# A change to a kernel

A Trainium2 kernel in raw Bass. Each change is traced through the code before it is run; then its result is given, and at the end why.

## The inputs

From the reference program:

~~~python
D_MODEL = 2048
BATCH = 1
SEQ = 256
DEPTH = 1
CTX_LEN = 256
GRID_W = 64
MIX_WIDTH = D_MODEL
MLSTM_HEAD_DIM = 128
MLSTM_HEADS = (MIX_WIDTH // 2) // MLSTM_HEAD_DIM
MLSTM_WIDTH = MLSTM_HEADS * MLSTM_HEAD_DIM
MLSTM_CHUNK = 128
DIFF_V_DIM = 128
DIFF_QK_DIM = DIFF_V_DIM // 2
DIFF_HEADS = (MIX_WIDTH - MLSTM_WIDTH) // DIFF_V_DIM
DIFF_WIDTH = DIFF_HEADS * DIFF_V_DIM
ROPE_FREQS = DIFF_QK_DIM // 4
ROPE_BASE = 10000.0
Q_BLOCK = 128
D_FF = 5632
CONV_W = 3
N_MOD = 6
EPS = 1e-6
OFF_MQ = 0
OFF_MK = MLSTM_WIDTH
OFF_MV = 2 * MLSTM_WIDTH
OFF_MO = 3 * MLSTM_WIDTH
OFF_MG = 4 * MLSTM_WIDTH
OFF_DQ = OFF_MG + 4 * MLSTM_HEADS
OFF_DK = OFF_DQ + DIFF_HEADS * 2 * DIFF_QK_DIM
OFF_DV = OFF_DK + DIFF_HEADS * 2 * DIFF_QK_DIM
IN_COLS = OFF_DV + DIFF_WIDTH
DEPTH_2 = 2
ROPE_THETA = 10000.0
GQA_HEADS = 8
GQA_KV_HEADS = 2
GQA_GROUP = GQA_HEADS // GQA_KV_HEADS
GQA_HEAD_DIM = 128
GQA_WIDTH = GQA_HEADS * GQA_HEAD_DIM
MLA_HEADS = 8
MLA_NOPE_DIM = 128
MLA_ROPE_DIM = 64
def setup_inputs(seed=0):
    out = dict(first_inputs(seed))
    for name, value in second_inputs(seed + 1).items():
        if name != "x":
            out[name + "_2"] = value
    return out
def setup_inputs(seed=0):
    import zlib
    import numpy as np
    out = dict(_drawn_inputs(seed))
    spreads = {}
    factors = {'g_pre_mix': 4.003,
     'g_post_mix': 3.4,
     'conv_qk_b': 8.0,
     'g_mlstm': 6.493,
     'lambda_q1': 8.0,
     'lambda_k1': 2.952,
     'lambda_q2': 2.944,
     'g_diff': 4.935,
     'g_pre_ffn': 2.818,
     'g_post_ffn': 3.78,
     'conv_ffn_b': 7.447,
     'ctx_2': 4.299,
     'b_ada_2': 8.0,
     'norm_g_2': 8.0,
     'q_gain_2': 8.0,
     'k_gain_2': 8.0,
     'cq_gain_2': 8.0,
     'ckv_gain_2': 8.0,
     'w_uq_2': 3.735,
     'final_g_2': 2.911}
    for name, (base, spread) in spreads.items():
        noise = np.random.default_rng([zlib.crc32(name.encode()), seed]).standard_normal(out[name].shape)
        drawn = base * np.exp(spread * noise) if base else spread * noise
        out[name] = __import__('jax').numpy.asarray(drawn.astype(out[name].dtype))
    for name, factor in factors.items():
        out[name] = (out[name] * factor).astype(out[name].dtype)
    return out
~~~

## The kernel

This version passes the check below. Parts that the changes do not touch are left out, as marked.

~~~python
import math
from contextlib import ExitStack
import numpy as np
import concourse.bass as bass
from concourse import mybir
F32 = mybir.dt.float32
F32R = mybir.dt.float32r
I32 = mybir.dt.int32
ACT = mybir.ActivationFunctionType
ALU = mybir.AluOpType
AX_X = mybir.AxisListType.X
P = 128
D = 2048
KT = D // P
LAT_TILES = (0, 1)
ALL_TILES = (0, 1, 2, 3)
CTX_TILES = (2, 3)
TOK = 4 * P
HEADS = 8
HD = 128
# ... lines 21 to 29 left out
SPLIT_SLOTS = 4
# ... lines 31 to 77 left out
    def __init__(self, kind, w, ktiles, col, width, tiles, lhs, act, dve, pe=None, pool=None, store=None):
        self.kind, self.w, self.ktiles, self.col, self.width = kind, w, ktiles, col, width
        self.tiles, self.lhs = tiles, lhs
# ... lines 81 to 97 left out
        self.order = list(range(self.n_units))
# ... lines 99 to 112 left out
        self.steps = steps
        self.hooks = hooks
# ... lines 115 to 118 left out
        self.early = 0
        self.ready = None
# ... lines 121 to 148 left out
def build(nc, A):
    ctx = ExitStack()
    with ctx:
# ... lines 152 to 236 left out
        lat_lo = sem("lat_lo")
# ... lines 238 to 276 left out
        a_out = sem("a_out")
# ... lines 278 to 290 left out
        order = {"act": act_order, "dve": dve_order, "pool": pool_order}
        def chain(eng, who, ins):
            counts[who] += 1
            ins.then_inc(order[who], 1)
            eng.wait_ge(order[who], counts[who])
        x_spill = nc.dram_tensor("x_spill", [2 * P, D], F32, kind="Internal").ap()
        xc_spill = nc.dram_tensor("xc_spill", [2 * P, D], F32, kind="Internal").ap()
        gate_rows = nc.dram_tensor("gate_rows", [5, D], F32, kind="Internal").ap()
# ... lines 299 to 307 stand in the diff
        acc_turned = [0, 0]
        def number_units(steps):
            for g, j in steps:
                g.slots.append(counted["slot"])
                landings[counted["slot"] % RAW_SLOTS] += 16 if g.pick is None else 16 * UNIT_K
# ... lines 313 to 334 left out
        def gemms(mains, sums=(), lead=8, tail=3, rest=4, side=None, first=None, then=None, start=(), hooks=None, hosts=None, prev=(), fill=0, ready=None, late=None, needs=None):
# ... lines 336 to 350 left out
            steps, place_of = list(start), []
# ... lines 352 to 356 left out
            for i, m in enumerate(sums):
# ... lines 358 to 363 left out
                n = mains.index(alone[at][0]) if at < len(alone) else len(mains) - 1
# ... lines 365 to 371 left out
                first_at = steps.index((m, 0))
# ... lines 373 to 384 left out
            phase.ready = ready
            if fill:
                program[-1][2].fill_next = (phase, fill)
            program.append(("gemms", None, phase))
# ... lines 389 to 408 left out
        def head_norms(dve, parts, stats, scratch, after=None):
# ... lines 410 to 412 left out
            for x, _ in parts:
# ... lines 414 to 416 left out
                yield
                chain(dve, "dve", dve.reduce_sum(ms[:, at_:at_ + n], sq, AX_X))
                chain(dve, "dve", dve.tensor_scalar(ms[:, at_:at_ + n], ms[:, at_:at_ + n], 1.0 / d, None, ALU.mult))
                yield
# ... lines 421 to 424 left out
            yield
            at_ = 0
            for x, gain in parts:
                for h in range(x.shape[1]):
# ... lines 429 to 434 left out
                    if h % 4 == 3:
                        yield
                at_ += x.shape[1]
            chain(dve, "dve", last)
            yield
        def rope_parts(x, n, half, cos, sin, s1, s2):
# ... lines 441 to 452 left out
            def join(dve):
# ... lines 454 to 490 left out
        V_GMIX, V_GFFN, V_NORM = 64, 80, (96, 112)
# ... lines 492 to 533 left out
        stage(early={"act": s0_act_loads}, pool=s0_pool, pe=s0_pe, act=s0_act, dve=s0_dve)
        neg_lam = lam[:, 5:6]
        tc = {"pe": 5, "act": 3, "dve": 6, "pool": 0}
        def step(who, n=1):
# ... lines 538 to 540 left out
        def mod_groups(w, b, pair, vecs):
            out = []
            for q in range(D // 512):
                for blk, vec in vecs:
# ... lines 545 to 564 left out
                    def dve(e, g, i=i, vec=vec, q=q):
                        e.wait_ge(mod_out, i + 1)
                        turned = banks[g.bank + 1][:, :].rearrange("p (k r) -> p k r", r=P)
# ... lines 568 to 578 left out
        def sum_groups(w, b, pair, blk, vec=None, both=0, row=None, gain=None):
            out = []
            for half in range(D // FMA_W):
# ... lines 582 to 588 left out
                turned = max(acc_used[a] for a in mine)
# ... lines 590 to 594 left out
                def pool(e, mine=mine, turned=turned, zeroed=zeroed, col=col, row0=row0, half=half):
                    if turned:
                        e.wait_ge(sum_out, turned)
# ... lines 598 to 658 left out
                def dve(e, g, mine=mine, half=half, row0=row0):
# ... lines 660 to 672 left out
                    ready = row0 if gain is None else row0 + 2
                    if ready:
                        e.wait_ge(rows_stored, 16 * ready)
# ... lines 676 to 700 left out
        fill = {}
        n_seen = {"k": KT, "sq": 1, "res": 0}
        def join_hooks(steps, parts):
            hooks = {"pe": {}, "act": {}, "dve": {}, "pool": {}}
            for who, at, what in parts(lambda g, j: steps.index((g, j))):
                hooks[who].setdefault(at, []).append(what)
            return hooks
        def norm_join(group0, X, nt, z, tmp, hi, lo, gain, v_shift, v_scale, pre, late, spin):
            kb = n_seen["k"]
            n_seen["k"] += KT
# ... lines 711 to 713 left out
            zb = n_seen["z"] = n_seen.get("z", -KT // 2) + KT // 2
            def scale_dve(q):
                def dve(e):
                    if q >= 2:
                        e.wait_ge(norm_tr, kb + 2 * q - 2)
                    for t in range(nt):
                        last = e.tensor_scalar(z[:, q % 2, t, :], X[:, t, 2 * P * q:2 * P * q + 2 * P], tiny[:, 56 + t:57 + t], None, ALU.mult)
# ... lines 721 to 732 left out
            def spin_pe(e):
                before = group0.banks_from
                e.wait_ge(evac_act, before.number + 1)
                e.wait_ge(evac_dve, before.number + 1)
                for _ in range(spin):
                    e.matmul(banks[group0.bank + 3][:, :], ident, cst[:, 0:512], start=True, stop=True)
# ... lines 739 to 748 left out
            scales = n_seen["scale"] = n_seen.get("scale", 0) + 1
# ... lines 750 to 761 left out
            def cast_pool(q):
                def pool(e):
                    k = 2 * q + 1
                    e.wait_ge(norm_aff, kb + k + 1)
                    e.tensor_copy(hi[:, k, 0:w], tmp[:, k % 4, 0:w]).then_inc(norm_hi, 1)
                return pool
            def split_dve(q):
                def dve(e):
                    for k in (2 * q, 2 * q + 1):
                        if k % 2:
                            e.wait_ge(norm_hi, (kb + k + 1) // 2)
                        else:
                            e.wait_ge(norm_aff, kb + k + 1)
                            chain(e, "dve", e.tensor_copy(hi[:, k, 0:w], tmp[:, k % 4, 0:w]))
                        e.tensor_tensor(lo[:, k, 0:w], tmp[:, k % 4, 0:w], hi[:, k, 0:w].bitcast(F32),
                                        ALU.subtract).then_inc(norm_split, 1)
                return dve
            def hooks(steps):
                def parts(at):
                    yield "act", 0, pre["act"]
                    yield "dve", 0, first_dve
                    yield "pool", 0, pre["pool"]
                    yield "pe", 0, spin_pe
                    for q in range(KT // 2):
                        yield "pe", at(group0, max(q - 1, 0)), turn_pe(q)
                        later = 0 if q < 2 else at(group0, 7) + 1 if q == 7 else at(group0, q + 1)
                        yield "act", later, affine_act(q)
                        yield "pool", later, cast_pool(q)
                        yield "dve", later, split_dve(q)
                        if q + 2 < KT // 2:
                            yield "dve", later, scale_dve(q + 2)
                return join_hooks(steps, parts)
            def ready(e, k):
                e.wait_ge(norm_split, kb + k + 1)
            return hooks, ready
        def turn_piece(X, tiles, k, hi, lo, scale):
            n = n_seen["lat"] = n_seen.get("lat", 0) + 1
            w = P * len(tiles)
            def pe(e, bank):
                e.wait_ge(lat_lo, n - 1)
                for t in range(len(tiles)):
                    mm = e.transpose(bank[:, P * t:P * t + P], X[:, t, P * k:P * k + P], ident)
                mm.then_inc(lat_tr, 1)
            def act(e, bank):
                e.wait_ge(lat_tr, n)
                e.activation(hi[:, k, 0:w], bank[:, 0:w], ACT.Copy, scale=vecT[:, scale + k:scale + k + 1]).then_inc(lat_hi, 1)
            def dve(e, bank):
                e.wait_ge(lat_hi, n)
                e.scalar_tensor_tensor(lo[:, k, 0:w], bank[:, 0:w], vecT[:, scale + k:scale + k + 1],
                                       hi[:, k, 0:w].bitcast(F32), ALU.mult, ALU.subtract).then_inc(lat_lo, 1)
            return pe, act, dve
        def rows_piece(X, hi, lo):
            n = n_seen["lat"] = n_seen.get("lat", 0) + 1
            def pe(e, bank):
                e.wait_ge(lat_lo, n - 1)
                for t in range(4):
                    mm = e.transpose(bank[:, P * t:P * t + P], X[:, t, :], ident)
                mm.then_inc(lat_tr, 1)
            def act(e, bank):
                e.wait_ge(lat_tr, n)
                e.activation(hi[:, :], bank[:, :], ACT.Copy).then_inc(lat_hi, 1)
            def dve(e, bank):
# ... lines 824 to 830 stand in the diff
            b0 = 4 - 4 * (counted["main"] % 2)
            w = P * nt
            def turn_pe(q):
# ... lines 834 to 839 stand in the diff
                            e.wait_ge(cat_lo_done, base + i - 3)
                        for t in range(nt):
                            mm = e.transpose(banks[b0 + i % 4][:, P * t:P * t + P], X[:, t, P * k:P * k + P], ident)
                        mm.then_inc(cat_tr, 1)
                return pe
            def hi_act(q):
                def act(e):
                    for i in (2 * q, 2 * q + 1):
                        e.wait_ge(cat_tr, base + i + 1)
                        e.activation(hi[:, 2 * order[q] + i % 2, 0:w], banks[b0 + i % 4][:, 0:w], ACT.Copy).then_inc(cat_hi_done, 1)
                return act
            def lo_dve(q):
                def dve(e):
                    for i in (2 * q, 2 * q + 1):
                        k = 2 * order[q] + i % 2
                        e.wait_ge(cat_hi_done, base + i + 1)
                        e.tensor_tensor(lo[:, k, 0:w], banks[b0 + i % 4][:, 0:w], hi[:, k, 0:w].bitcast(F32),
                                        ALU.subtract).then_inc(cat_lo_done, 1)
                return dve
            def hooks(steps):
                def parts(at):
                    for q in range(KT // 2):
                        yield "pe", at(group0, max(q - 2, 0)), turn_pe(q)
                        later = at(group0, 7) + 1 if q == 7 else at(group0, q + 1)
                        yield "act", later, hi_act(q)
                        yield "dve", later, lo_dve(q)
                    if more is not None:
                        yield from more(at)
                return join_hooks(steps, parts)
            def ready(e, k):
                e.wait_ge(cat_lo_done, base + k + 1)
            def turned(e):
                e.wait_ge(cat_tr, base + KT)
            return hooks, ready, turned
        def act_copies(dst, func=ACT.Copy):
            def act(e, g):
                for j, t in enumerate(g.tiles):
# ... lines 877 to 880 left out
        def dve_copies(dst):
            def dve(e, g):
                for j, t in enumerate(g.tiles):
# ... lines 884 to 887 left out
        def proj(w, ktiles, col, width, tiles, lhs, dst):
            return Group("A", w, ktiles, col, width, tiles, lhs, act_copies(dst), dve_copies(dst))
        def proj_act(w, ktiles, col, width, tiles, lhs, dst):
            def act(e, g):
                for j, t in enumerate(g.tiles):
# ... lines 893 to 896 left out
            return Group("A", w, ktiles, col, width, tiles, lhs, act, dve)
        a_items, a_heads, a_kheads = [0], [0], [0]
        def attention(nheads, qtiles, key_tiles, comps, scale, q_of, k_of, v_of, out_of, bufs, group=1, pool=None, extra={}, ahead=0, probs_free=None):
# ... lines 900 to 902 left out
            N = len(items)
            ib, hb, kb = a_items[0], a_heads[0], a_kheads[0]
            a_items[0] += N
# ... lines 906 to 913 left out
            if C == 2:
                q_bank, k_bank, scores_banks, turned, products = banks[7], banks[1], ((2, 3), (4, 5)), (0, 0), (6, 6)
            else:
                q_bank, k_bank, scores_banks, turned, products = banks[0], banks[1], ((2,), (3,)), (4, 5), (6, 7)
# ... lines 918 to 932 left out
            def pe_scores(e, i):
                h, n = items[i]
                gi = ib + i
# ... lines 936 to 945 left out
            def pe_turn(e, i):
                gi = ib + i
# ... lines 948 to 950 left out
                for j in range(nk):
                    mm = e.transpose(banks[turned[i % 2]][:, P * j:P * j + P], Pb[:, i % 2, 0, P * j:P * j + P], ident)
                mm.then_inc(a_tr, 1)
            def pe_pv(e, i):
                h, n = items[i]
                gi = ib + i
                e.wait_ge(a_trcopy, gi + 1)
                if i >= lag:
                    e.wait_ge(a_out, gi - lag + 1)
# ... lines 960 to 963 left out
            def pe(e):
                for s in range(-3, N + 1):
                    if s in extra:
                        e.wait_ge(a_kcopy, kidx(items[min(s + 2, N - 1)][0]) + 1)
                        extra[s][0](e, k_bank)
                    if 0 <= s + 3 < N and items[s + 3][1] == 0:
                        pe_prep(e, items[s + 3][0])
                    if 0 <= s + 2 < N:
                        pe_scores(e, s + 2)
                    if 0 <= s < N:
# ... lines 974 to 976 left out
            def act_kcopy(e, h):
                e.wait_ge(a_prep, hb + h + 1)
                if h >= 2 * group:
                    e.wait_ge(a_scores, ib + (h - group) * nq)
# ... lines 981 to 995 left out
            def act_trcopy(e, i):
# ... lines 997 to 1000 left out
                e.activation(PT[:, i % 2, 0:keys], banks[turned[i % 2]][:, 0:keys], ACT.Copy).then_inc(a_trcopy, 1)
# ... lines 1002 to 1014 left out
            def dve_qcopy(e, h):
                e.wait_ge(a_prep, hb + h + 1)
                if h >= 2:
                    e.wait_ge(a_scores, ib + (h - 1) * nq)
                last = e.tensor_scalar(qT[:, h % 2, 0:nq * P], q_bank[:, 0:nq * P], scale, None, ALU.mult)
                last.then_inc(a_qcopy, 1)
            def dve_max(e, i):
                e.wait_ge(a_scores, ib + i + 1)
                if i >= 4:
                    e.wait_ge(a_out, ib + i - 3)
# ... lines 1025 to 1027 left out
            def dve_probs(e, i):
                e.wait_ge(a_exp, ib + i + 1)
# ... lines 1030 to 1036 left out
            def dve_out(e, i):
                h, n = items[i]
                e.wait_ge(a_pv, ib + i + 1)
                e.wait_ge(a_probs, ib + i + 1)
                o = out_of(h, qtiles[n])
                e.tensor_scalar(o, banks[products[i % 2]][:, 0:P], stat(i, 0, 2), None, ALU.mult).then_inc(a_out, 1)
            def dve(e):
                for s in range(-3, N + 1):
                    if 0 <= s + 3 < N and items[s + 3][1] == 0:
# ... lines 1046 to 1048 left out
                    if 0 <= s + 2 < N:
                        dve_max(e, s + 2)
                    if 0 <= s + 1 < N:
                        dve_probs(e, s + 1)
                    if 0 <= s - 1 < N:
                        dve_out(e, s - 1)
                    for n in range(ahead):
                        if s == N - 2 * (ahead - n) + 1:
                            fill["dve"](e, n)
            stage(fill=ahead, pe=pe, act=act, dve=dve, pool=pool or (lambda e: None))
        a_splits = [0]
        def queries_nope_rope(q_bank, nq, qn, qr_of, q_hi, q_lo, qr, k_hi, k_lo, kr_hi, kr_lo):
            ib, hb, sb = a_items[0], a_heads[0], a_splits[0]
            w = nq * P
            n_qr = n_seen["a_qr"] = n_seen.get("a_qr", 0) + 1
# ... lines 1064 to 1069 left out
            def act(e, h):
                if h >= 2:
                    e.wait_ge(a_scores, ib + (h - 1) * nq)
# ... lines 1073 to 1100 left out
        def queries_grouped(q_bank, k_bank, nq, q_of, k_of, scale, q_hi, q_lo, k_hi, k_lo, k_free):
            ib, hb, sb = a_items[0], a_heads[0], a_splits[0]
            khb = n_seen.setdefault("khi", 0)
            a_kheads[0] += HEADS // 4
            n_seen["khi"] += HEADS // 4
            w = nq * P
            def pe(e, h):
                if h % 4 == 0:
                    if h > 0:
                        e.wait_ge(lat_lo, k_free)
# ... lines 1111 to 1117 left out
            def act(e, h):
# ... lines 1119 to 1121 left out
                if h >= 2:
                    e.wait_ge(a_scores, ib + (h - 1) * nq)
# ... lines 1124 to 1136 left out
        def layer_attention(entry, qtiles, keys_of, queries, v_of, out_of, bufs, gates, gate_col, gates_out, extra={}, ahead=0, probs_free=None):
            prep_pe, prep_act, prep_dve, scores, _ = queries
            free, last_group, last_sum = entry
# ... lines 1140 to 1142 left out
            N = len(items)
            ib, hb, kb = a_items[0], a_heads[0], a_kheads[0]
            a_items[0] += N
            a_heads[0] += HEADS
            a_splits[0] += HEADS
            score_banks, turned, products = (free, free + 1), (4 - free, 5 - free), (6 - free, 7 - free)
            extra_bank = banks[free + 3]
            lead = 4 if nq == 2 else 6
            gb = n_seen.setdefault("gate_heads", 0)
            n_seen["gate_heads"] += HEADS // 2
            def pool(e):
                if last_sum is not None:
# ... lines 1155 to 1162 stand in the diff
            def span_of(i):
                tiles = keys_of(qtiles[items[i][1]])
                return tiles, slice(P * tiles[0], P * tiles[-1] + P), P * len(tiles)
            def new_head(s):
                return 0 <= s + lead < N and items[s + lead][1] == 0
            def pe_scores(e, i):
# ... lines 1169 to 1173 left out
                if i >= 2:
                    e.wait_ge(a_exp, ib + i - 1)
                scores(e, banks[score_banks[i % 2]][:, 0:keys], h, slice(P * n, P * n + P), c).then_inc(a_scores, 1)
            def pe_turn(e, i):
                e.wait_ge(a_exp, ib + i + 1)
# ... lines 1179 to 1181 left out
                if i >= 2:
                    e.wait_ge(a_trcopy, ib + i - 1)
                for j in range(len(span_of(i)[0])):
                    mm = e.transpose(banks[turned[i % 2]][:, P * j:P * j + P], Pb[:, i % 2, P * j:P * j + P], ident)
                mm.then_inc(a_tr, 1)
            def pe_pv(e, i):
                tiles = span_of(i)[0]
                e.wait_ge(a_trcopy, ib + i + 1)
                if i >= 2:
                    e.wait_ge(a_out, ib + i - 1)
                for j, t in enumerate(tiles):
                    mm = e.matmul(banks[products[i % 2]][:, 0:P], PT[:, i % 2, P * j:P * j + P], v_of(items[i][0], t),
                                  start=j == 0, stop=j == len(tiles) - 1)
                mm.then_inc(a_pv, 1)
            def pe(e):
                for s in range(-lead, N + 1):
# ... lines 1198 to 1202 left out
                    if 0 <= s + 2 < N:
# ... lines 1204 to 1206 left out
                    if 0 <= s < N:
                        pe_turn(e, s)
                    if 0 <= s - 1 < N:
# ... lines 1210 to 1213 left out
            def act_exp(e, i):
                keys = span_of(i)[2]
                e.wait_ge(a_max, ib + i + 1)
                if i == 0 and probs_free is not None:
                    e.wait_ge(*probs_free)
                if i >= 2:
                    e.wait_ge(a_tr, ib + i - 1)
                e.activation(Pb[:, i % 2, 0:keys], banks[score_banks[i % 2]][:, 0:keys], ACT.Exp,
                             bias=stat(i, 0), accum_out=stat(i, 1)).then_inc(a_exp, 1)
            def act_trcopy(e, i):
                keys = span_of(i)[2]
                e.wait_ge(a_tr, ib + i + 1)
                if i >= 2:
                    e.wait_ge(a_pv, ib + i - 1)
                e.activation(PT[:, i % 2, 0:keys], banks[turned[i % 2]][:, 0:keys], ACT.Copy).then_inc(a_trcopy, 1)
            def act(e):
                for s in range(-lead, N + 1):
                    if 0 <= s + 1 < N:
# ... lines 1232 to 1234 left out
                    if 0 <= s < N:
# ... lines 1236 to 1238 left out
                    for n in range(ahead):
                        if s == N - 2 * (ahead - n):
                            fill["act"](e, n)
            def dve_max(e, i):
                e.wait_ge(a_scores, ib + i + 1)
                if i >= 4:
                    e.wait_ge(a_out, ib + i - 3)
                e.reduce_max(stat(i, 0), banks[score_banks[i % 2]][:, 0:span_of(i)[2]], AX_X, negate=True).then_inc(a_max, 1)
            def dve_sums(e, i):
                e.wait_ge(a_exp, ib + i + 1)
                e.reciprocal(stat(i, 2), stat(i, 1)).then_inc(a_probs, 1)
            def dve_out(e, i):
# ... lines 1251 to 1255 left out
                e.wait_ge(a_pv, ib + i + 1)
                e.wait_ge(a_probs, ib + i + 1)
                e.scalar_tensor_tensor(o, product, stat(i, 2), gates[:, h % 2, n, :], ALU.mult, ALU.mult).then_inc(a_out, 1)
            def dve(e):
                for s in range(-lead, N + 1):
                    if s in extra:
                        extra[s][2](e, extra_bank)
                    if 0 <= s + 2 < N:
                        dve_max(e, s + 2)
                    if 0 <= s + 1 < N:
                        dve_sums(e, s + 1)
                    if 0 <= s - 1 < N:
                        dve_out(e, s - 1)
                    if new_head(s) and s > -lead:
                        prep_dve(e, items[s + lead][0])
# ... lines 1271 to 1277 stand in the diff
        mods = mod_groups(w_mod, b_mod, 0, [(0, 0), (1, 1)])
        w_ada, b_ada = A["w_ada_2"], A["b_ada_2"]
        sums_mix = sum_groups(w_mod, b_mod, 0, 2, row=0, gain=A["g_post_mix"][0])
        rows_mix = n_rows[0]
# ... lines 1282 to 1377 left out
        gs = []
        for q in range(2):
            gs.append(proj(w_in, KT, OFF_DQ + 512 * q, 512, LAT_TILES, lhs1,
                           lambda t, q=q: o1[:, t, 1024 + 512 * q:1536 + 512 * q]))
        for q in range(2):
            gs.append(proj(w_in, KT, OFF_DK + 512 * q, 512, ALL_TILES, lhs1, lambda t, q=q: dk[:, t, 512 * q:512 * q + 512]))
        for q in range(2):
            gs.append(proj(w_in, KT, OFF_DV + 512 * q, 512, ALL_TILES, lhs1, lambda t, q=q: dv[:, t, 512 * q:512 * q + 512]))
        rs1 = place("b1_rs1", [P, 1024], W0 + 48 * KB)
        rs2 = place("b1_rs2", [P, 1024], W0 + 52 * KB)
        dq0, dq1, dk0, dk1 = gs[0:4]
        dk_group = dk1
        def drope_dve(e):
            e.wait_ge(evac_act, dk_group.number + 1)
            e.wait_ge(evac_dve, dk_group.number + 1)
            for src in (o1[:, :, 1024:2048], dk[:, :, :]):
                for t in LAT_TILES:
# ... lines 1395 to 1405 left out
                    yield
                    chain(e, "dve", e.tensor_tensor(x3, x3, cosv.unsqueeze(1).broadcast_to([P, 16, 64]), ALU.mult))
                    yield
                    chain(e, "dve", e.tensor_tensor(src[:, t, :], src[:, t, :], rs1[:, :], ALU.add))
        def rows_out(e):
            e.wait_ge(rows_stored, 16 * rows_mix)
        whole = lambda g: [(g, j) for j in range(g.n_units)]
# ... lines 1413 to 1424 left out
        hooks = {"pe": {}, "act": {}, "dve": {}, "pool": {}}
        def hook(hooks, who, at, what):
            hooks[who].setdefault(at, []).append(what)
# ... lines 1428 to 1942 left out
        stage(fill=SPLIT_SLOTS, pe=m_pe, act=m_act, pool=m_pool, dve=m_dve)
# ... lines 1944 to 1980 left out
        def residual(last_group, u, X, out, junk, need, ctx_done=None):
# ... lines 1982 to 2048 left out
        def up_group(j, half, conv):
# ... lines 2050 to 2066 left out
            def turned(e):
# ... lines 2068 to 2112 left out
        gs = []
# ... lines 2114 to 2168 left out
        def layer(l, RA, RB, X, pre_norm, prev, late):
            last = l == 1
            tag = f"l{l}"
            qt = LAT_TILES if last else ALL_TILES
            nq = len(qt)
            hi = place(tag + "_hT_hi", [P, KT, TOK], RA, F32R)
            lo = place(tag + "_hT_lo", [P, KT, TOK], RA + 32 * KB, F32R)
# ... lines 2176 to 2222 left out
            gs = [Group("A", w, KT, 1024, 512, ALL_TILES, lhs, kv_act, kv_dve)]
# ... lines 2224 to 2230 left out
            for i, (c, dcol) in enumerate(((1536, 0), (2048, 512), (3648, 1024), (4160, 1536))):
                n = n_gst[0]
                n_gst[0] += 1
                def g_act(e, g, i=i, n=n):
                    if n >= 2:
                        e.wait_ge(g_stored[n % 2], 16 * (n // 2))
                    for j, t in enumerate(g.tiles):
# ... lines 2238 to 2246 left out
                gs.append(Group("A", w, KT, c, 512, qt, lhs, g_act, g_dve, store=g_pool))
# ... lines 2248 to 2258 left out
            q_group, kr_group = gs[2], gs[5]
            for g in gs[0:-1]:
# ... lines 2261 to 2264 left out
            join, ready_norm = norm_join(gs[0], X, 4, z, tmp, hi, lo, V_NORM[l], 6 + 3 * l, 7 + 3 * l,
                                         dict(pre_norm, pool=norm_pool), late, 4 if last else 7)
            rs_now = n_seen["rs"] = n_seen.get("rs", 0) + 1
            scaled_now = n_seen["scaled"] = n_seen.get("scaled", 0) + nl
# ... lines 2269 to 2306 left out
            def in_hooks(steps):
                hooks = join(steps)
                hook(hooks, "dve", main_units(steps, 1, q_group), heads_rsqrt)
                hook(hooks, "dve", main_units(steps, 2, q_group), heads_rsqrt_rest)
                qh = [q[:, t, :].rearrange("p (n d) -> p n d", d=HD) for t in qt]
                kh = [k[:, t, :].rearrange("p (n d) -> p n d", d=HD) for t in range(4)]
                qs = [(qh[t][:, h, :], y_h[:, 8 * t + h:8 * t + h + 1]) for t in qt for h in range(8)]
# ... lines 2314 to 2331 left out
            gemms(gs, sums_g0 + sums_l1[0] if not last else sums_g1, then=gates_stored,
                  hosts=None if last else [(5, 15), (26, 17), (45, 14), (63, 12)],
                  hooks=in_hooks, ready=ready_norm, prev=prev, fill=3, late=late)
            kr_hi = place(tag + "_kr_hi", [P, TOK], RB + 60 * KB, F32R)
            kr_lo = place(tag + "_kr_lo", [P, TOK], RB + 62 * KB, F32R)
            pieces = [turn_piece(cq, qt, k_, cqT_hi, cqT_lo, V_CQ[l]) for k_ in range(4)]
# ... lines 2338 to 2340 left out
            keys_of = lambda t: ALL_TILES if t in LAT_TILES else CTX_TILES
# ... lines 2342 to 2345 left out
            in_last, in_before, in_phase = gs[-1], gs[-2], program[-1][2]
            in_sum = sums_g1[-1] if last else sums_l1[0][-1]
            free = 4 - in_last.bank
            queries = queries_grouped(banks[free + 2], banks[free + 3], nq, lambda h, n: q[:, n, HD * h:HD * h + HD],
                                      lambda hk, t: k[:, t, HD * hk:HD * hk + HD], HD ** -0.5, *gbufs, n_seen["lat"] - (len(pieces) if last else 0))
            g_prep_pe, g_prep_act, g_prep_dve = queries[0:3]
            n_heads = n_seen["heads_done"] = n_seen.get("heads_done", 0) + 1
# ... lines 2353 to 2360 left out
            def first_head_dve(e):
                e.wait_ge(unit_used, in_last.units[-1] + 1)
                g_prep_dve(e, 0)
            def exp_table(e):
                chain(e, "act", e.activation(tiny[:, 126:127], tiny[:, 127:128], ACT.Exp))
            hook(in_phase.hooks, "pe", in_phase.steps.index((in_last, 4)), first_head_pe)
# ... lines 2367 to 2373 stand in the diff
                            gates, 0, (g_stored[1], 16 * (n_gst_now // 2 - 1)), extra={FIRST + n: p for n, p in enumerate(pieces)}, ahead=3)
            k_hi = place(tag + "_k_hi", [P, HEADS, TOK], RB, F32R)
            k_lo = place(tag + "_k_lo", [P, HEADS, TOK], RB + 16 * KB, F32R)
            qn = place(tag + "_qn", [P, HEADS, P * nq], RB + 32 * KB)
            qr_dup = [o[:, t, 1024:2048].rearrange("p (h c d) -> p h c d", c=2, d=64) for t in range(nq)]
# ... lines 2379 to 2382 left out
            def q_nope(h0):
# ... lines 2384 to 2389 left out
                g = Group("B", A["w_uq_2"][l], 4, 0, 512, qt, (cqT_hi, cqT_lo), act, dve)
                g.pick = (192, 0, HD, h0, 4)
                return g
            def q_rope():
                def act(e, g):
                    for j, t in enumerate(g.tiles):
# ... lines 2396 to 2403 left out
                g = Group("A", A["w_uq_2"][l], 4, 0, 512, qt, (cqT_hi, cqT_lo), act, dve)
                g.pick = (192, HD, 64, 0, HEADS)
                return g
            def k_nope(h0):
                kn = n_seen["k_nope"] = n_seen.get("k_nope", 0) + 4
# ... lines 2409 to 2423 left out
            def v_part(h0, how):
                g = how(A["w_ukv_2"][l], 4, 0, 512, ALL_TILES, (ckT_hi, ckT_lo), lambda t: vm[:, t, HD * h0:HD * h0 + 512])
                g.pick = (256, HD, HD, h0, 4)
                return g
            gs = [q_nope(0), q_nope(4), q_rope(), k_nope(0), k_nope(4), v_part(0, proj), v_part(4, proj)]
            uq_group = gs[2]
            for g in gs[0:6]:
# ... lines 2431 to 2433 left out
            def qr_hooks(steps):
# ... lines 2435 to 2438 left out
                    x_ = qr_dup[t][:, :, 0, :]
                    parts += rope_parts(x_, HEADS, 32, cst[:, c:c + 32], cst[:, c + 32:c + 64], sc1[:, :], sc2[:, :])
                    parts.append(lambda e, t=t: chain(e, "dve", e.tensor_copy(qr_dup[t][:, :, 1, :], qr_dup[t][:, :, 0, :])))
                parts.append(lambda e: e.sem_inc(rope_done, 1))
# ... lines 2443 to 2449 stand in the diff
                  place(tag + "_mqr", [P, 2, TOK], RB + 56 * KB, F32R))
            mbufs = (place(tag + "_mP", [P, 2, TOK], T + 8 * KB), place(tag + "_mPT", [P, 2, TOK], T + 12 * KB))
            up_last, up_before, up_phase = gs[-1], gs[-2], program[-1][2]
            free = 4 - up_last.bank
            queries = queries_nope_rope(banks[free + 2], nq, qn, lambda h, n: o[:, n, 1024 + HD * h:1024 + HD * h + HD], *mq, k_hi, k_lo, kr_hi, kr_lo)
            m_prep_pe = queries[0]
            first_rope_act, first_nope_act, first_rope_dve, first_nope_dve = queries[4]
# ... lines 2457 to 2459 left out
                e.wait_ge(evac_dve, up_before.number + 1)
                m_prep_pe(e, 0)
            def products_done(e):
                e.wait_ge(unit_used, up_last.units[-1] + 1)
# ... lines 2464 to 2470 stand in the diff
            c_hi = place(tag + "_cat_hi", [P, KT, P * nq], RB, F32R)
            c_lo = place(tag + "_cat_lo", [P, KT, P * nq], RB + 8 * KB * nq, F32R)
            gate = place(tag + "_gate", [P, 1 if last else 2, D], RA + 32 * KB)
            n_gate = 1 if last else 2
# ... lines 2475 to 2478 left out
            def res_pool(e):
                load_gate(e)
                turned(e)
# ... lines 2482 to 2490 left out
            n_res = n_seen.setdefault("out", 0)
            n_seen["out"] += 4 * nq
            def res_act(i):
                def act(e, g):
                    for j, t in enumerate(g.tiles):
# ... lines 2496 to 2500 left out
            def res_dve(i):
                def dve(e, g):
# ... lines 2503 to 2506 left out
                    for j, t in enumerate(g.tiles):
# ... lines 2508 to 2542 left out
                return dve
            gs = [Group("A", A["w_out_2"][l], KT, 512 * i, 512, qt, (c_hi, c_lo), last_act if last and i == 3 else res_act(i),
                        last_dve if last and i == 3 else res_dve(i)) for i in range(4)]
            if last:
# ... lines 2547 to 2554 stand in the diff
                e.wait_ge(evac_act, out_group.number + 1)
                chain(e, "dve", e.reduce_sum(tiny[:, 112:112 + nq], tiny[:, 0:4 * nq].rearrange("p (t i) -> p t i", i=4), AX_X))
                rsqrt(e, tiny[:, 112:112 + nq], tiny[:, 56:56 + nq], tiny[:, 64:64 + nq], 1.0 / D)
            if not last:
                sums_l1[1][1].late = True
                for g in gs[0:3]:
                    g.leave_units = 3
                gemms(gs, sums_l1[1], hosts=[(2, 12), (18, 13)], hooks=join, ready=ready_cat)
# ... lines 2563 to 2566 left out
                return Xr, dict(act=lambda e: None, dve=sums_in, pool=spill), gs[2:4]
            def fin_hooks(steps):
                hooks = join(steps)
                for i in range(3):
                    hook(hooks, "dve", main_units(steps, 2, gs[i]), final(i))
                return hooks
            gemms(gs, [], lead=6, hooks=fin_hooks, ready=ready_cat)
# ... lines 2574 to 2580 left out
        def split_early(e, phase, split, n):
            for g, j in phase.steps[:n]:
                split(e, g, j)
            phase.early = n
        def split_and_leave(e, who, phase, split, leave, side=None):
            work = None
            hooks = phase.hooks.get(who, {})
            for at, (g, j) in enumerate(phase.steps + [(None, 0)]):
                for piece in phase.ahead_of_leaves[who] if g is None else ():
# ... lines 2590 to 2592 left out
                for m in phase.row_leaves.get(at, []) if who == "dve" else ():
                    m.copy_rows(e, m)
                for done in phase.leaves[who].get(at, []):
# ... lines 2596 to 2600 left out
                if g is not None and at >= phase.early:
# ... lines 2602 to 2607 left out
        def barrier(e, who, n, wait=True):
            if who == "pool":
                e.sem_inc(stage_done, 1)
            else:
                e.drain().then_inc(stage_done, 1)
            if wait:
                e.wait_ge(stage_done, 4 * n)
        def walk(e, who, do_gemms, split=None):
            n_bar = 0
            pending = False
            for at, (kind, how, what) in enumerate(program):
                if kind == "gemms":
# ... lines 2620 to 2626 stand in the diff
                    pending = False
                    if ready is not None:
                        phase = program[at + 1][2]
                        phase.ready = ready
                        fill[who] = lambda e, phase=phase: split_early(e, phase, split, AHEAD)
                    if ahead:
                        phase = program[at + 1][2]
                        phase.early = ahead
                        fill[who] = lambda e, n, phase=phase: split(e, *phase.steps[n])
                    if early is not None and who in early:
# ... lines 2637 to 2644 stand in the diff
            for phase in [what for kind, _, what in program if kind == "gemms"]:
                for g, j in phase.steps:
                    s = g.slots[j]
                    if s == 3:
                        for t in range(4):
# ... lines 2650 to 2658 left out
                    r = slice(UNIT_K * P * g.order[j], UNIT_K * P * (g.order[j] + 1))
# ... lines 2660 to 2749 left out
        def pe_unit(e, g, j, ready=None, tiles=None):
# ... lines 2751 to 2755 left out
            hi, lo = slot(w_hi[u % SPLIT_SLOTS], g.width), slot(w_lo[u % SPLIT_SLOTS], g.width)
            for kk in range(UNIT_K):
                k = UNIT_K * g.order[j] + kk
                first, last = UNIT_K * j + kk == 0, UNIT_K * j + kk == g.ktiles - 1
                if ready is not None:
                    ready(e, UNIT_K * j + kk)
                if g.kind == "A":
                    xh, xl = g.lhs
                    for q, t in enumerate(g.tiles):
                        if tiles is not None and t not in tiles:
# ... lines 2766 to 2768 left out
                        e.matmul(o, xh[:, k, tok], hi[:, kk, :], start=first, stop=False)
                        e.matmul(o, xh[:, k, tok], lo[:, kk, :], start=False, stop=False)
                        mm = e.matmul(o, xl[:, k, tok], hi[:, kk, :], start=False, stop=last)
                else:
                    xh, xl = g.lhs
                    n = P * len(g.tiles)
                    for q in range((g.width + P - 1) // P):
# ... lines 2776 to 2778 left out
                        e.matmul(o, hi[:, kk, c], xh[:, k, 0:n], start=first, stop=False)
# ... lines 2780 to 2790 left out
        def _(pe):
# ... lines 2792 to 2810 left out
            def do(e, phase):
                hooks = phase.hooks.get("pe", {})
                held = []
# ... lines 2814 to 2855 left out
~~~

## The check

Each version is built for the chip and then run in the instruction-level simulator with its race detector on. The run must end, and the outputs must be finite and agree with the reference within bounds. A version can fail by a data race, a semaphore race, a deadlock, NaN or inf, wrong values, a read of memory that it has not written, or a refusal by the build. The simulator fills memory that was never written with NaN and refuses most reads of bytes that still belong to an earlier tile.

## Change 1, to the kernel above

~~~diff
--- before.py
+++ after.py
@@ -299,9 +299,9 @@
         g_spill = nc.dram_tensor("g_spill", [TOK, 2 * HEADS * HD], F32, kind="Internal").ap()
         program = []
         stage_count = [0]
-        def stage(early=None, ready=None, fill=0, joined=False, **engines):
+        def stage(early=None, ready=None, fill=0, joined=False, runs_on=False, **engines):
             stage_count[0] += 1
-            program.append(("stage", (early, ready, fill, joined), engines))
+            program.append(("stage", (early, ready, fill, joined, runs_on), engines))
         counted = {"main": 0, "slot": 0, "unit": 0, "fma": 0, "sum": 0, "group": 0, "mod": 0, "plain": 0, "rows": 0}
         slot_free = []
         landings = [0] * RAW_SLOTS
@@ -824,7 +824,7 @@
                 e.wait_ge(lat_hi, n)
                 e.tensor_tensor(lo[:, :], bank[:, :], hi[:, :].bitcast(F32), ALU.subtract).then_inc(lat_lo, 1)
             return pe, act, dve
-        def turn_join(group0, X, tiles, hi, lo, order, held=0, more=None):
+        def turn_join(group0, X, tiles, hi, lo, order, held=0, more=None, rows_out=0):
             base = n_seen.setdefault("cat", 0)
             n_seen["cat"] += KT
             nt = len(tiles)
@@ -834,6 +834,8 @@
                 def pe(e):
                     if held and order[q] < held:
                         e.wait_ge(mix_done, 1)
+                    if rows_out and q == 1:
+                        e.wait_ge(a_out, rows_out)
                     for i in (2 * q, 2 * q + 1):
                         k = 2 * order[q] + i % 2
                         if i >= 4:
@@ -1155,8 +1157,7 @@
                     e.wait_ge(sum_out, last_sum.number + 1)
                 e.wait_ge(*gates_out)
                 for h in range(HEADS):
-                    if h >= 2:
-                        e.wait_ge(a_out, ib + (h - 1) * nq)
+                    e.wait_ge(a_out, ib + max(h - 1, 0) * nq)
                     c = gate_col + HD * h
                     e.dma_start(gates[:, h % 2, :, :], g_spill[0:P * nq, c:c + HD].rearrange("(t p) d -> p t d", p=P)
                                 ).then_inc(gh_landed[h % 2], 16)
@@ -1271,7 +1272,8 @@
                     for n in range(ahead):
                         if s == N - 2 * (ahead - n) + 1:
                             fill["dve"](e, n)
-            stage(fill=ahead, joined=True, pe=pe, act=act, dve=dve, pool=pool)
+            stage(fill=ahead, joined=True, runs_on=True, pe=pe, act=act, dve=dve, pool=pool)
+            return ib + N
         w_mod, b_mod = A["w_mod"][0], A["b_mod"]
         x1 = place("b1_x", [P, 4, D], W0)
         x_dram, ctx_dram = A["x"][0], A["ctx"][0]
@@ -2367,7 +2369,7 @@
             hook(in_phase.hooks, "act", in_phase.steps.index((in_last, 7)), first_head_act)
             in_phase.ahead_of_leaves["dve"].append(first_head_dve)
             hook(in_phase.hooks, "act", len(in_phase.steps), exp_table)
-            layer_attention((free, in_last, in_sum), qt, keys_of, queries,
+            heads_out = layer_attention((free, in_last, in_sum), qt, keys_of, queries,
                             lambda h, t: v[:, t, HD * (h // 4):HD * (h // 4) + HD],
                             lambda h, t: o[:, t, HD * h:HD * h + HD],
                             (place(tag + "_gP", [P, 2, TOK], RA + 20 * KB), place(tag + "_gPT", [P, 2, TOK], RA + 28 * KB)),
@@ -2443,7 +2445,10 @@
                 hook(hooks, "dve", main_units(steps, 1, uq_group), qr_ready)
                 for n, part in enumerate(parts):
                     hook(hooks, "dve", main_units(steps, 1 + min(n // 2, 3), uq_group), part)
+                hook(hooks, "pe", 0, lambda e: e.wait_ge(lat_lo, latents))
+                hook(hooks, "pe", steps.index((gs[1], 0)), lambda e: e.wait_ge(a_out, heads_out))
                 return hooks
+            latents = n_seen["lat"]
             gemms(gs, hooks=qr_hooks)
             T = RA + 48 * KB
             mq = (place(tag + "_mq_hi", [P, 2, TOK], T, F32R), place(tag + "_mq_lo", [P, 2, TOK], T + 4 * KB, F32R),
@@ -2464,7 +2469,7 @@
             hook(up_phase.hooks, "pe", up_phase.steps.index((up_last, 1)), first_rope_pe)
             up_phase.ahead_of_leaves["act"] += [first_rope_act, products_done, first_nope_act]
             up_phase.ahead_of_leaves["dve"] += [first_rope_dve, first_nope_dve]
-            layer_attention((free, up_last, None), qt, keys_of, queries,
+            all_out = layer_attention((free, up_last, None), qt, keys_of, queries,
                             lambda h, t: vm[:, t, HD * h:HD * h + HD],
                             lambda h, t: o[:, t, 1024 + HD * h:1024 + HD * h + HD], mbufs,
                             gates, 1024, (g_stored[1], 16 * (n_gst_now // 2)), ahead=3)
@@ -2547,8 +2552,9 @@
                 gs[3].tail = SPLIT_SLOTS
             out_group = gs[3]
             def loads_at(at):
+                yield "pool", 0, lambda e: e.wait_ge(a_out, all_out)
                 yield "pool", at(gs[0], 7) + 1, res_pool
-            join, ready_cat, turned = turn_join(gs[0], o, qt, c_hi, c_lo, list(range(8)), more=loads_at)
+            join, ready_cat, turned = turn_join(gs[0], o, qt, c_hi, c_lo, list(range(8)), more=loads_at, rows_out=all_out)
             def sums_in(e, meanwhile=None):
                 if meanwhile is not None:
                     meanwhile(e)
@@ -2620,7 +2626,7 @@
                     do_gemms(e, what)
                     pending = True
                 else:
-                    early, ready, ahead, joined = how
+                    early, ready, ahead, joined, runs_on = how
                     if pending and not joined:
                         n_bar += 1
                         barrier(e, who, n_bar)
@@ -2637,8 +2643,9 @@
                         early[who](e)
                     if who in what:
                         what[who](e)
-                    n_bar += 1
-                    barrier(e, who, n_bar, wait=who != "pe" or ready is None)
+                    if not runs_on:
+                        n_bar += 1
+                        barrier(e, who, n_bar, wait=who != "pe" or ready is None)
         block = ctx.enter_context(nc.Block())
         @block.sync
         def _(sp):
~~~

### Trace

1. The hunks in order.
 - `stage` gains `runs_on`, stored as a fifth field of the program tuple.
 - `turn_join` gains `rows_out`. Its PE piece for `q == 1` waits `a_out`. It touches banks `b0..b0+3` and reads `X`.
 - The `layer_attention` pool waits `a_out` for every head, before writing `gates[:, h % 2]`.
 - `layer_attention` stages get `runs_on=True` and return `ib + N`.
 - The first call's result is `heads_out`. The second call's is `all_out`.
 - The up-projection phase gets two PE hooks: `lat_lo >= latents` at step 0, and `a_out >= heads_out` at `(gs[1], 0)`.
 - The output phase gets a pool hook at 0 waiting `a_out >= all_out`, and `rows_out=all_out`.
 - `walk` unpacks five fields and skips the closing barrier (`stage_done`) for `runs_on` stages.

2. Barrier counting. `n_bar` is incremented next to each `barrier` call, and every engine walks the same `program`. Skipping a `runs_on` stage therefore skips it on pe, act, dve and pool alike, and `4 * n` stays consistent. `joined=True` already suppressed the opening barrier, and `pending = False` still runs. Whether the sync queue waits on `stage_done` by a fixed count is in lines left out; no printed line does so.

3. Does `a_out` count what the new waits need? `dve_out` increments it once per item in both `attention` and `layer_attention`, and `a_items[0] += N` follows each. With `nq = 4`, N is 32 by the `(h - 1) * nq` indexing. With `ib` items before it, the last `dve_out(N-1)` brings `a_out` to `ib + 32`, which is the returned value. For `nq = 2` it is `ib + 16`. Only DVE raises this semaphore, so no other increment can satisfy the wait.

4. Boundary from GQA attention to the up phase, PSUM. `free = 4 - in_last.bank`, so with `in_last.bank = 4`, `free = 0`: scores in 0 and 1, query preparation in 2, the piece bank in 3, turned in 4 and 5, products in 6 and 7. Main groups alternate halves, as `4 - 4 * (counted["main"] % 2)` assumes, so `gs[0]` takes banks 0 to 3 and `gs[1]` takes 4 to 7.
 Can `gs[0]` overwrite scores still being read? `pe_turn(N-1)` waits `a_exp >= ib+N`. `act_exp` waited `a_max`, so both readers have finished. Bank 2 is read by the splits whose products the last head's scores consumed. Bank 3 is read by the pieces' ACT and DVE halves. The final piece raises `lat_lo` after `lat_hi`, and the new hook waits for `latents`. That closes banks 0 to 3.

5. Banks 4 to 7 before `gs[1]`. Turned banks are read by `act_trcopy`, and `pe_pv(N-1)` waits `a_trcopy >= ib+N`. Product banks are read by `dve_out`. PE waits inside attention only up to `ib + i - 1`, that is, `ib+N-2` at the last item, so the last two products are uncovered there. The hook `a_out >= heads_out` stands before the first `gs[1]` unit and covers them.

6. Is `latents` the right number? It is read after `pieces` are built and before `gemms`. `turn_piece` and `rows_piece` each add one to `n_seen["lat"]` and their DVE part adds one to `lat_lo`. The value is therefore the total through the last GQA piece, and those run inside the stage from `extra`. The first up unit reads `cqT_hi/cqT_lo`; `lat_lo` implies `lat_hi` for that piece, so both operands are written before the read.

7. SBUF in the up phase. `qn` at `RB + 32 KB`, `k_hi` at `RB` and `k_lo` at `RB + 16 KB` reuse earlier space. Evacuations follow PE units, and PE matmuls complete in program order (the Trainium skill's tensor engine page). So when `gs[0]` is evacuated, every attention read by PE is over.
 Can ACT write `qn` while DVE still runs its last `dve_out`? That instruction touches `gates`, `o`, a product bank and `stat`. `gates` and `o` are also live alongside `qn` in the second attention, so they cannot share its bytes. Writes by later groups come after the `a_out` hook. No overlap follows.

8. Pool in the second attention. This up phase has no sums and no pool hooks printed, so pool can reach the gate loads early. For h = 0 the wait is `a_out >= ib`, and `ib` equals `heads_out`: all GQA readers of both `gates` slots are finished. For h = 1 the wait is also `ib`; h = 2 gives `ib + nq`, head 0 finished with slot 0. The last, h = 7, gives `ib + 6*nq`, heads 0 to 5 done, and slot 1 was last read by head 5. The previous DMA on each `gh_landed` had to land before the `dve_out` that used it, so two loads do not share a semaphore in flight. In the first attention `ib` counts only finished items, so the wait passes.

9. Boundary from MLA attention to the output phase. `up_last.bank = 4 - free`, so `gs[0]` takes `free..free+3` and `b0 = 4 - free`. With `free = 0`: `turn_pe(0)` writes banks 4 and 5, which are the turned banks, closed by the `a_trcopy` waits. It reads `o` column blocks 0 and 1, GQA heads 0 and 1, already covered by `heads_out`.
 `turn_pe(1)` writes banks 6 and 7, the products, and the new wait precedes its loop. `turn_pe(0)`, `turn_pe(1)` and `turn_pe(2)` are all hooked at step 0 and appended in that order, so column blocks 8 to 15 (q = 4 to 7) and every reuse of the product banks come after `all_out`. The default `rows_out=0` leaves other callers unchanged.
 Banks `free..free+3` for `gs[0]`: scores are closed by `a_exp`, and preparation by the scores that consumed it.

10. SBUF at that boundary. With `nq = 4`, `c_hi` at `RB` covers `k_hi/k_lo`, read in the attention by PE only. `hi_act(0)` waits `cat_tr >= base+1`, a transpose behind all attention matmuls on PE. `c_lo` covers `qn` and the rope buffers. DVE writes it, and the ACT reads of `qn` finished before the last head's scores.
 ACT's statistics in `tiny` come with evacuations, behind the PE wait on `all_out`.

11. Does pool load `gate` at `RA + 32 KB` too early? Pool does not advance with PE, so position `at(gs[0], 7) + 1` alone orders nothing. The hook at 0 waits `all_out`. The last `dve_out` implies `a_pv`, which implies all PE and ACT work of the attention, so this is as strong as the removed barrier for that region. The loads after `turned(e)` keep their `cat_tr` wait.

12. Deadlock? `dve_out(N-1)` runs at `s = N` inside the DVE stage, before any of DVE's up or output work but the ahead splits. It needs `pe_pv(N-1)`, which PE issues at `s = N` before leaving. The last ahead split for DVE (`n = 2`) is at `s = N-1` and concerns `AHEAD`-style slots already used before the change. No new wait points back to the engine that blocks.

13. Weighing. The riskiest new access is the output phase's transpose into the product banks, and of the unfinished rows of `o`; `e.wait_ge(a_out, rows_out)` at `q == 1` closes it. Next are `gs[0]` of the up phase, closed by `lat_lo >= latents`, and the gate reload, closed by `ib + max(h - 1, 0) * nq`. What remains open is only in lines left out: sync-queue uses of `stage_done` and the exact placements. The forecast is a pass.

Verdict before the run: it passes the check (chance of passing: 82 in 100).

### Result

The version passed the check. It also gave the right result on a Trainium2 chip.

## Why change 1 passed

A near version failed with a data race:

~~~text
RaceCondition: Single-core race (core 0)
WRITE(l0_gates_171) without proper synchronization with prior op WRITE(l0_gates_171) that updates gh_landed0 to 64, but this WRITE only waited on gh_landed0 >= 48. Both are SDMA packets (numbered per (queue, engine) ring, over the whole run, in the order their producers registered them): prior is packets on SWDGE queue 0 (qPoolDynamic) engines 0,1,2,3,4,5,6,7,8,9,10,11,12,13,14,15 (#91 on engine 0); current is packets on SWDGE queue 0 (qPoolDynamic) engines 0,1,2,3,4,5,6,7,8,9,10,11,12,13,14,15 (#93 on engine 0): same ring (engine 0), but no packet from #91 up to (not including) #93 carries DM [cut]
[cut]
~~~

From that version to this one:

~~~diff
--- before.py
+++ after.py
@@ -835,6 +835,6 @@
                     if held and order[q] < held:
                         e.wait_ge(mix_done, 1)
-                    if rows_out and q in (0, KT // 4):
-                        e.wait_ge(a_out, rows_out if q else rows_out - 1)
+                    if rows_out and q == 1:
+                        e.wait_ge(a_out, rows_out)
                     for i in (2 * q, 2 * q + 1):
                         k = 2 * order[q] + i % 2
@@ -1158,6 +1158,5 @@
                 e.wait_ge(*gates_out)
                 for h in range(HEADS):
-                    if h >= 2:
-                        e.wait_ge(a_out, ib + (h - 1) * nq)
+                    e.wait_ge(a_out, ib + max(h - 1, 0) * nq)
                     c = gate_col + HD * h
                     e.dma_start(gates[:, h % 2, :, :], g_spill[0:P * nq, c:c + HD].rearrange("(t p) d -> p t d", p=P)
@@ -2554,4 +2553,5 @@
             out_group = gs[3]
             def loads_at(at):
+                yield "pool", 0, lambda e: e.wait_ge(a_out, all_out)
                 yield "pool", at(gs[0], 7) + 1, res_pool
             join, ready_cat, turned = turn_join(gs[0], o, qt, c_hi, c_lo, list(range(8)), more=loads_at, rows_out=all_out)
~~~

The easiest place to break was Pool's first gate load of the second attention, now that `runs_on=True` removes the closing barrier. Each attention makes four loads per slot, so `gh_landed0` ends the first one at 64. Pool's last wait there, for h = 7, is `ib + 6 * nq`. It covers heads 0 to 5, hence only three slot-0 loads, 48.

The near version kept `if h >= 2`, so head 0 of the next attention issued its DMA with nothing more known. The message shows exactly that: a WRITE of `l0_gates` that waited only for 48 against the WRITE that brings 64. Packets #91 and #93 fit loads h = 6 and the next h = 0, with h = 7 likely between.

This version waits `ib + max(h - 1, 0) * nq`. For h = 0 that is `ib`, equal to `heads_out`, so the last `dve_out` of the first attention has finished. The wait on `gh_landed` in `dve_out` is in lines left out, but the 48 in the message fits it.

The rule comes from the DMA skill page: two DMAs on one queue are not ordered, and only the full completion count shows that data landed. The other two differing places, `q == 1` and the Pool wait on `all_out`, are not named by the message; a fault there in the near version was not run.

The trace in hindsight. The forecast was right. Step 8 decided it: it took the gate reload, found `ib` equal to `heads_out`, and counted h = 7 as `ib + 6*nq`, heads 0 to 5, which recounts correctly. No conclusion is false, but two details are loose. Step 9's `free = 0` does not go with step 4's: seven up groups lie between, so with alternating halves it would be 4, and the same bank argument holds mirrored. Step 10's `c_lo` over `qn` holds only for `nq = 4`; for `nq = 2` it starts at `RB + 16 KB` and covers `k_lo`.

Step 8's claim that each load landed before `dve_out` used it rests on left-out lines. So do step 4's assumed `in_last.bank = 4`, step 10's statistics in `tiny`, and step 11's `load_gate`. Step 13 ranked the product banks as riskiest and the reload third, while the near run fell on the reload. The pass settles in the simulator the doubt over sync-queue uses of `stage_done` and the unseen placements; the chip run gave the right result separately.

To carry over. When a barrier between two stages is removed, check the first trips of the next stage's DMA loop, where `if h >= 2` skips the wait: the earlier DMA into that slot must be known landed, here through its full semaphore count, as the queue does not order the two.
